# A change to a kernel

A Trainium2 kernel in Tile for eight cores. Each change is traced through the code before it is run; then its result is given, and at the end why.

## The inputs

From the reference program:

~~~python
D_MODEL = 1024
BATCH = 1
SEQ = 1024
DEPTH = 1
EPS = 1e-6
POOL_WINDOWS = (2, 4, 8, 16)
N_POOL_GROUPS = len(POOL_WINDOWS)
POOL_WIDTH = D_MODEL // 2
POOL_GC = POOL_WIDTH // N_POOL_GROUPS
HEAD_DIM = 64
N_Q_HEADS = (D_MODEL // 2) // HEAD_DIM
N_KV_HEADS = 2
GROUP = N_Q_HEADS // N_KV_HEADS
ATTN_WIDTH = N_Q_HEADS * HEAD_DIM
KV_WIDTH = N_KV_HEADS * HEAD_DIM
WINDOW = 128
BLOCK = 128
NEG_INF = -1e30
ROPE_THETA = 500000.0
ROT_DIM = HEAD_DIM // 4
N_BRANCHES = 2
GATE_WIDTH = N_BRANCHES * D_MODEL
IN_SPLITS = (POOL_WIDTH, POOL_WIDTH + ATTN_WIDTH, POOL_WIDTH + ATTN_WIDTH + KV_WIDTH,
             POOL_WIDTH + ATTN_WIDTH + 2 * KV_WIDTH)
IN_WIDTH = POOL_WIDTH + ATTN_WIDTH + 2 * KV_WIDTH + GATE_WIDTH
D_FF = 4 * D_MODEL
kernel_name = "hybrid_pool_swa_sink_gated_block"
_drawn_inputs = setup_float32
def setup_float32(seed: int = 0) -> dict:
    key = jax.random.key(0)
    ks = jax.random.split(key, 16)
    nrm = jax.random.normal
    f32 = jnp.float32
    def gain(k):
        return 1.0 + 0.1 * nrm(k, (DEPTH, D_MODEL), f32)
    return {
        "x": nrm(ks[0], (BATCH, SEQ, D_MODEL), f32),
        "g_mix_pre": gain(ks[1]),
        "w_in": nrm(ks[2], (DEPTH, D_MODEL, IN_WIDTH), f32) * D_MODEL ** -0.5,
        "b_in": 0.02 * nrm(ks[3], (DEPTH, IN_WIDTH), f32),
        "w_pool": nrm(ks[4], (DEPTH, N_POOL_GROUPS, POOL_GC, POOL_GC), f32) * POOL_GC ** -0.5,
        "pool_scale": 1.0 + 0.1 * nrm(ks[5], (DEPTH, POOL_WIDTH), f32),
        "attn_sinks": 0.5 * nrm(ks[6], (DEPTH, N_Q_HEADS), f32),
        "w_branch_pool": nrm(ks[7], (DEPTH, POOL_WIDTH, D_MODEL), f32) * POOL_WIDTH ** -0.5,
        "w_branch_attn": nrm(ks[8], (DEPTH, ATTN_WIDTH, D_MODEL), f32) * ATTN_WIDTH ** -0.5,
        "w_out": nrm(ks[9], (DEPTH, D_MODEL, D_MODEL), f32) * D_MODEL ** -0.5,
        "g_mix_post": gain(ks[10]),
        "g_mlp_pre": gain(ks[11]),
        "w_up": nrm(ks[12], (DEPTH, D_MODEL, D_FF), f32) * D_MODEL ** -0.5,
        "w_down": nrm(ks[13], (DEPTH, D_FF, D_MODEL), f32) * D_FF ** -0.5,
        "g_mlp_post": gain(ks[14]),
    }
def setup_float32(seed=0):
    import zlib
    import numpy as np
    out = dict(_drawn_inputs(seed))
    spreads = {}
    factors = {'b_in': 3.3, 'attn_sinks': 8.0}
    for name, (base, spread) in spreads.items():
        noise = np.random.default_rng([zlib.crc32(name.encode()), seed]).standard_normal(out[name].shape)
        drawn = base * np.exp(spread * noise) if base else spread * noise
        out[name] = __import__('jax').numpy.asarray(drawn.astype(out[name].dtype))
    for name, factor in factors.items():
        out[name] = (out[name] * factor).astype(out[name].dtype)
    return out
def setup_inputs():
    return {k: jnp.asarray(v).astype(jnp.bfloat16) for k, v in setup_float32(0).items()}
~~~

## The kernel

This version passes the check below. Lines that stand in the diff are not repeated here, as marked.

~~~python
import numpy as np
import ml_dtypes
from concourse import mybir
import concourse.bass as bass
from concourse.libnrt import logical_to_physical_core_id, get_dma_mask_from_physical, PhysicalAddress
BF = mybir.dt.bfloat16
F32 = mybir.dt.float32
ALU = mybir.AluOpType
ACTF = mybir.ActivationFunctionType
D = 1024
EPS = 1e-6
NEG = -1e30
# ... lines 13 to 18 stand in the diff
def _tables():
    pos = np.arange(1024, dtype=np.float32)
# ... lines 21 to 46 stand in the diff
    ph = logical_to_physical_core_id(lg, arm.node_id_4 & 1, trn_type="TRN2")
    pa = PhysicalAddress.from_phys(ph)
    return pa, get_dma_mask_from_physical(arm.pa.phys, ph)
def _first8(mask):
    bits = [e for e in range(16) if mask >> e & 1][-8:]
    return sum(1 << e for e in bits)
def kernel(tc, ins, outs):
    nc = tc.nc
    out = outs[0]
    G = [list(range(8))]
    POOL, SP, PE = mybir.EngineType.Pool, mybir.EngineType.SP, mybir.EngineType.PE
    rope_np, tab_np = _tables()
    rope_d = nc.inline_tensor(rope_np, name="rope_tab")
    tab_d = nc.inline_tensor(tab_np, name="core_tab")
    id_d = nc.inline_tensor(np.eye(128).astype(ml_dtypes.bfloat16), name="ident_tab")
    with (
        tc.tile_pool(name="w", bufs=1) as wp,
        tc.tile_pool(name="a", bufs=1) as ap,
        tc.tile_pool(name="ps", bufs=8, space=bass.MemoryType.PSUM) as psp,
    ):
        def bank(dt=F32):
            n = 512 if dt == F32 else 1024
# ... lines 69 to 163 stand in the diff
            def send(arm, rank, dst, src, sem, mask_of=lambda m: m):
                pa, m = _peer(arm, rank)
                cc.remote_dma(dst, src, remote_sem=cc.sems[sem], pid=pa.pnc, routing_id=pa.rid, dma_engine_mask=mask_of(m))
            def pair_exchange(dst, src, sem):
# ... lines 168 to 356 stand in the diff
            nc.gpsimd.tensor_tensor(xg, xs[:], gmlp[:], op=ALU.mult)
            COLS = ((0, 512), (512, 256), (768, 256))
            ssm = T("ssm", [128, 4], F32)
# ... lines 360 to 367 stand in the diff
            r1 = T("r1", [128, 1], F32)
# ... lines 369 to 377 stand in the diff
                sl = slice(q4 * 256, q4 * 256 + 256)
                nc.vector.scalar_tensor_tensor(x2b[:, sl], mg[:, sl], r1[:], xg[:, sl], op0=ALU.mult, op1=ALU.add)
                tb = bank(BF)
                for k in range(2):
# ... lines 382 to 388 stand in the diff
            nc.vector.tensor_tensor(x2, x2, xs[:], op=ALU.add)
            msq = T("msq", [128, 1], F32)
            e4 = T("e4", [128, 1], F32)
            nc.scalar.activation(junk[:], x2, ACTF.Square, scale=1.0 / 32, accum_out=msq[:])
# ... lines 393 to 400 stand in the diff
                    w = wup[g * 2 + e // 2]
                    for k in range(8):
                        nc.tensor.matmul(b[:, e * 128:(e + 1) * 128], lhsT=w[:, k, (e % 2) * 128:(e % 2) * 128 + 128], rhs=x2T[:, who, k, :], start=(k == 0), stop=(k == 7))
                rl = rls[:, who * 4 + g, :]
                nc.scalar.activation(rl, b[:], ACTF.Relu)
                nc.vector.tensor_tensor(ffT[:, who, 4 * g:4 * g + 4, :].rearrange("p e r -> p (e r)"), rl, rl, op=ALU.mult)
            for who, g in ((0, 0), (0, 1), (0, 2), (1, 0), (0, 3), (1, 1), (1, 2), (1, 3)):
                up(who, g)
            def down(b, who, c0, cn, last=True):
                for f in range(16):
                    nc.tensor.matmul(b[:, 0:cn], lhsT=ffT[:, who, f, :], rhs=wdn[f // 2][:, f % 2, c0:c0 + cn], start=(f == 0), stop=(last and f == 15))
            for hf in range(2):
# ... lines 413 to 419 stand in the diff
                b = bank()
                down(b, 0, c0, cn, last=False)
                nc.tensor.matmul(b[:, 0:cn], lhsT=ident[:], rhs=frecv[:, c0:c0 + cn], start=False, stop=True)
                nc.scalar.activation(junk[:, c0:c0 + cn], b[:, 0:cn], ACTF.Square, scale=1.0 / 32, accum_out=ssf[:, ci:ci + 1])
                nc.vector.tensor_tensor(fg[:, c0:c0 + cn], b[:, 0:cn], gfin[:, c0:c0 + cn], op=ALU.mult)
            rf = T("rf", [128, 1], F32)
            nc.vector.scalar_tensor_tensor(ssf[:, 3:4], ssf[:, 0:1], e4[:], ssf[:, 1:2], op0=ALU.add, op1=ALU.add)
            nc.vector.tensor_tensor(rf[:], ssf[:, 3:4], ssf[:, 2:3], op=ALU.add)
            nc.gpsimd.tensor_tensor(rf[:], rf[:], nhalf[:], op=ALU.pow)
            for hf in range(2):
                sl = slice(hf * 512, (hf + 1) * 512)
                nc.vector.scalar_tensor_tensor(fin[:, sl], fg[:, sl], rf[:], x2[:, sl], op0=ALU.mult, op1=ALU.add)
            orow = out[0].rearrange("(r p) f -> r p f", p=128)
# ... lines 433 to 444 stand in the diff
~~~

## The check

Each version is built for the chip and then run in the instruction-level simulator with its race detector on. The run must end, and the outputs must be finite and agree with the reference within bounds. A version can fail by a data race, a semaphore race, a deadlock, NaN or inf, wrong values, a read of memory that it has not written, or a refusal by the build. The simulator fills memory that was never written with NaN and refuses most reads of bytes that still belong to an earlier tile. Tile gives a tile its slot at its first write; tiles of one tag take their slots in the order in which the code first writes them, while other ready work may be reordered; a deadlock over slots is found when the kernel is built.

## Change 1, to the kernel above

~~~diff
--- before.py
+++ after.py
@@ -13,6 +13,12 @@
 def input_shard_spec():
     return {
         "x": (None, ("core_a", "core_b", "hbm"), None),
+        "w_pool": (None, "hbm", None, None),
+        "pool_scale": (None, "hbm"),
+        "attn_sinks": (None, "hbm"),
+        "w_branch_pool": (None, None, "hbm"),
+        "w_branch_attn": (None, None, "hbm"),
+        "w_out": (None, "hbm", None),
         "w_up": (None, None, "hbm"),
         "w_down": (None, "hbm", None),
     }
@@ -21,26 +27,31 @@
     inv = np.float32(500000.0) ** (-np.arange(0, 16, 2, dtype=np.float32) / np.float32(16))
     ang = pos[:, None] * inv[None, :].astype(np.float32)
     c, s = np.cos(ang), np.sin(ang)
-    rope = np.concatenate([c, c, -s, s], axis=1).astype(np.float32)
+    rows = np.concatenate([c, c, -s, s], axis=1).astype(np.float32).reshape(8, 128, 32)
+    rope = np.zeros((8, 128, 64), dtype=np.float32)
     q = np.arange(128)[:, None]
     k = np.arange(128)[None, :]
-    m_own = np.where(k <= q, 0.0, NEG)
-    tab = np.zeros((8, 128, 1280), dtype=np.float32)
+    tab = np.zeros((8, 128, 960), dtype=np.float32)
     src = np.arange(128)
     for core in range(8):
-        m_prev = np.where((k > q) & (core > 0), 0.0, NEG)
-        tab[core, :, 0:128] = m_prev
-        tab[core, :, 128:256] = m_own
-        for g, w in enumerate((2, 4, 8, 16)):
-            t = core * 128 + np.arange(128)
-            cnt = np.minimum(t + 1, w).astype(np.float32)
-            so = core * 128 + src
-            own = ((so[:, None] <= t[None, :]) & (so[:, None] > t[None, :] - w)) / cnt[None, :]
-            own = own - np.eye(128)
-            sp = so - 128
-            prev = ((sp[:, None] > t[None, :] - w) & (sp[:, None] >= 0)) / cnt[None, :]
-            tab[core, :, 256 + g * 128:384 + g * 128] = own
-            tab[core, :, 768 + g * 128:896 + g * 128] = prev
+        tab[core, :, 128:256] = np.where(k <= q, 0.0, NEG)
+        for who in range(2):
+            blk = core ^ who
+            rope[core, :, who * 32:who * 32 + 32] = rows[blk]
+            tab[core, :, who * 256:who * 256 + 128] = np.where((k > q) & (blk > 0), 0.0, NEG)
+            for g in range(2):
+                w = (2, 4, 8, 16)[2 * (core % 2) + g]
+                t = blk * 128 + np.arange(128)
+                cnt = np.minimum(t + 1, w).astype(np.float32)
+                so = blk * 128 + src
+                own = ((so[:, None] <= t[None, :]) & (so[:, None] > t[None, :] - w)) / cnt[None, :]
+                own = own - np.eye(128)
+                sp = so - 128
+                prev = ((sp[:, None] > t[None, :] - w) & (sp[:, None] >= 0)) / cnt[None, :]
+                o = 384 + (who * 2 + g) * 128
+                tab[core, :, o:o + 128] = own
+                o = 896 + (who * 2 + g) * 16
+                tab[core, :, o:o + 16] = prev[:, 0:16]
     return rope, tab.astype(ml_dtypes.bfloat16)
 def _peer(arm, rank):
     lg = arm.logical - arm.logical % 8 + rank
@@ -69,95 +80,78 @@
             return psp.tile([128, n], dt, name="bank", tag="bank")
         def T(name, shape, dt=BF):
             return ap.tile(shape, dt, name=name)
+        def W(name, shape, dt=BF, tag=None):
+            return wp.tile(shape, dt, name=name, tag=tag or name)
         issued = []
-        def load(dst, src, depth=3):
+        def after(d, name, reason):
+            tc.add_manual_dep(d.ins, name, mybir.DependencyInfo(mybir.DependencyClass.Sync, mybir.DependencyReason.DATA), reason=reason)
+        def load(dst, src, depth=3, behind=None):
             d = nc.sync.dma_start(out=dst, in_=src)
             if len(issued) >= depth:
-                tc.add_manual_dep(d.ins, issued[-depth].ins.name, mybir.DependencyInfo(mybir.DependencyClass.Sync, mybir.DependencyReason.DATA), reason="pace")
+                after(d, issued[-depth].ins.name, "pace")
+            if behind is not None:
+                after(d, behind.ins.name, "behind")
             issued.append(d)
         xs = T("xs", [128, D])
         ident = T("ident", [128, 128])
-        load(xs[:], ins["x"][0, :, :])
-        load(ident[:], id_d[:, :])
+        grow = T("grow", [8, 128])
+        load(xs[:], ins["x"][0, :, :], depth=9)
+        load(grow[:], ins["g_mix_pre"][0].rearrange("(k p) -> k p", p=128), depth=9)
+        load(ident[:], id_d[:, :], depth=9)
+        warm0 = T("warm0", [128, 512])
+        nc.vector.memset(warm0[:], 0.0)
         nhalf = T("nhalf", [128, 1], F32)
         nc.vector.memset(nhalf[:], -0.5)
         warm = T("warm", [128, 1], F32)
         nc.scalar.activation(warm[:], nhalf[:], ACTF.Exp)
         win = ins["w_in"][0].rearrange("(k p) c -> p k c", p=128)
-        wkv = wp.tile([128, 8, 256], BF, name="wkv", tag="wkv")
-        load(wkv[:], win[:, :, 1024:1280])
-        vecs = T("vecs", [128, 128])
-        brow = T("brow", [128, 1280])
+        wkvf = W("wkvf", [128, 8, 2, 2, 64])
+        load(wkvf[:].rearrange("p k t h d -> p k (t h d)"), win[:, :, 1024:1280], depth=9)
+        pid = nc.sync.partition_id()
+        hb = pid % 2
+        wqkv = W("wqkv", [128, 8, 384])
+        load(wqkv[:, :, 0:256], win[:, :, bass.ds(hb * 256 + 512, 256)], depth=9)
+        gpid = nc.gpsimd.partition_id()
+        ghb = gpid % 2
+        vecs = T("vecs", [16, 128])
+        brow = T("brow", [128, 640])
         e0 = T("e0", [128, 128])
         nc.vector.memset(vecs[:], 0.0)
         nc.vector.memset(brow[:], 0.0)
         nc.vector.memset(e0[:], 0.0)
         nc.vector.memset(e0[0:1, :], 1.0)
-        nc.gpsimd.dma_start(out=vecs[0:8, :], in_=ins["g_mix_pre"][0].rearrange("(k p) -> k p", p=128))
-        nc.gpsimd.dma_start(out=vecs[16:20, :], in_=ins["pool_scale"][0].rearrange("(k p) -> k p", p=128))
-        nc.gpsimd.dma_start(out=brow[0:1, :], in_=ins["b_in"][0:1, 0:1280])
-        sink = T("sink", [128, 8])
+        bin1 = ins["b_in"]
+        nc.gpsimd.dma_start(out=brow[0:1, 256:384].rearrange("a (t d) -> a t d", t=2), in_=bin1[0:1, 1024:1280].rearrange("a (t h d) -> a t h d", t=2, h=2)[:, :, bass.ds(ghb, 1), :].rearrange("a t h d -> a t (h d)"))
+        nc.gpsimd.dma_start(out=brow[0:1, 0:256], in_=bin1[0:1, bass.ds(ghb * 256 + 512, 256)])
+        nc.gpsimd.dma_start(out=brow[0:1, 384:640], in_=bin1[0:1, bass.ds(ghb * 256, 256)])
+        sink = T("sink", [128, 4])
         nc.gpsimd.dma_start(out=sink[:], in_=ins["attn_sinks"][0].partition_broadcast(128))
-        pid = nc.sync.partition_id()
-        hb = pid % 2
-        rope = T("rope", [128, 32], F32)
-        load(rope[:], rope_d[:][bass.ds(pid * 128, 128), :])
-        bgrow = T("bgrow", [8, 128])
-        load(bgrow[:], ins["b_in"][0].rearrange("(k p) -> k p", p=128)[bass.ds(hb * 8 + 10, 8), :])
-        wu = wp.tile([128, 8, 512], BF, name="wu", tag="wu")
-        for i in range(2):
-            load(wu[:, 4 * i:4 * i + 4, :], win[:, 4 * i:4 * i + 4, 0:512])
-        wq = wp.tile([128, 8, 512], BF, name="wq", tag="wq")
-        for i in range(2):
-            load(wq[:, 4 * i:4 * i + 4, :], win[:, 4 * i:4 * i + 4, 512:1024])
-        tab = T("tab", [128, 1280])
-        wg = wp.tile([128, 8, 1024], BF, name="wg", tag="wg")
-        for i in range(4):
-            load(wg[:, :, 256 * i:256 * i + 256], win[:, :, bass.ds(hb * 1024 + 1280 + 256 * i, 256)])
-            if i == 0:
-                load(tab[:], tab_d[:][bass.ds(pid, 1), :, :].rearrange("a p c -> p (a c)"))
-        wpool = wp.tile([128, 4, 128], BF, name="wpool")
-        load(wpool[:], ins["w_pool"][0].rearrange("g c d -> c g d"))
-        wbp = wp.tile([128, 4, 1024], BF, name="wbp", tag="wbp")
-        wba = wp.tile([128, 4, 1024], BF, name="wba", tag="wba")
-        for t, nm in ((wbp, "w_branch_pool"), (wba, "w_branch_attn")):
-            for i in range(2):
-                load(t[:, :, 512 * i:512 * i + 512], ins[nm][0].rearrange("(k p) c -> p k c", p=128)[:, :, 512 * i:512 * i + 512])
-        gpost = T("gpost", [128, D])
-        load(gpost[:], ins["g_mix_post"][0].partition_broadcast(128))
-        gmlp = T("gmlp", [128, D])
-        load(gmlp[:], ins["g_mlp_pre"][0].partition_broadcast(128))
-        wo = wp.tile([128, 8, 1024], BF, name="wo")
-        for i in range(4):
-            load(wo[:, 2 * i:2 * i + 2, :], ins["w_out"][0].rearrange("(k p) c -> p k c", p=128)[:, 2 * i:2 * i + 2, :])
-        wup = []
-        for i in range(8):
-            t = wp.tile([128, 8, 256], BF, name=f"wup{i}")
-            load(t[:], ins["w_up"][0].rearrange("(k p) c -> p k c", p=128)[:, :, 256 * i:256 * i + 256])
-            wup.append(t)
-        gfin = T("gfin", [128, D])
-        load(gfin[:], ins["g_mlp_post"][0].partition_broadcast(128))
-        wdn = []
-        for i in range(8):
-            t = wp.tile([128, 2, 1024], BF, name=f"wdn{i}")
-            load(t[:], ins["w_down"][0].rearrange("(k p) c -> p k c", p=128)[:, 2 * i:2 * i + 2, :])
-            wdn.append(t)
-        mask = tab[:, 0:256]
-        band_o = tab[:, 256:768].rearrange("p (g r) -> p g r", g=4)
-        band_p = tab[:, 768:1280].rearrange("p (g r) -> p g r", g=4)
-        own = T("own", [128, 896])
-        prevh = T("prevh", [128, 896])
+        nc.gpsimd.dma_start(out=vecs[0:2, :], in_=ins["pool_scale"][0].rearrange("(k p) -> k p", p=128))
+        brows = bin1[0].rearrange("(k p) -> k p", p=128)
+        for t in range(2):
+            nc.gpsimd.dma_start(out=vecs[8 + 4 * t:12 + 4 * t, :], in_=brows[bass.ds(ghb * 4 + 10 + 8 * t, 4), :])
+        wu = W("wu", [128, 8, 256], tag="wu")
+        load(wu[:], win[:, :, bass.ds(hb * 256, 256)], depth=3)
+        rope = T("rope", [128, 2, 32], F32)
+        load(rope[:].rearrange("p a b -> p (a b)"), rope_d[:][bass.ds(pid, 1), :, :].rearrange("a p c -> p (a c)"), depth=3)
+        big = T("big", [128, 2, 704])
+        prevh = T("prevh", [128, 2, 448])
         hT = T("hT", [128, 2, 8, 128])
-        tho = T("tho", [128, 2, 8, 128])
-        th = T("th", [128, 2, 8, 128])
+        yp = T("yp", [128, 2, 2, 128])
+        ypr = T("ypr", [128, 2, 2, 128])
+        ya = T("ya", [128, 2, 2, 128])
+        yar = T("yar", [128, 2, 2, 128])
+        mpart = T("mpart", [128, D])
+        mrecv = T("mrecv", [128, D])
         x2T = T("x2T", [128, 2, 8, 128])
         frecv = T("frecv", [128, D])
         every = T("every", [128, 7, D])
+        tho = T("tho", [128, 2, 8, 128])
         with (
             tc.collective(
                 replica_groups=G,
-                shared_outs=[prevh[:], hT[:, 1], th[:], x2T[:, 1], frecv[:], every[:]],
-                sems=12,
+                shared_outs=[prevh[:], hT[:, 1], ypr[:], yar[:], mrecv[:], x2T[:, 1], frecv[:], every[:]],
+                sems=16,
             ) as cc,
             tc.manual_schedule(engines={PE}),
         ):
@@ -168,189 +162,238 @@
                 for arm in tc.SwitchCoreId([POOL], n=256):
                     send(arm, (arm.logical % 8) ^ 1, dst, src, sem)
                 cc.wait_inc(cc.sems[sem], 16, acquire=[dst])
-            nsink = T("nsink", [128, 8], F32)
-            vb = bank(BF)
-            nc.tensor.transpose(vb[:, 0:128], vecs[:], ident[:])
-            nc.tensor.transpose(vb[:, 128:136], bgrow[:], ident[0:8, 0:8])
-            vt = T("vt", [128, 20], F32)
-            bgh = T("bgh", [128, 8], F32)
-            gT = vt[:, 0:8]
-            pscT = vt[:, 16:20]
+            wb = bank()
+            for _ in range(10):
+                nc.tensor.matmul(wb[:], lhsT=warm0[:, 0:128], rhs=warm0[:], start=True, stop=True)
+            gb = bank(BF)
+            nc.tensor.transpose(gb[:, 0:8], grow[:], ident[0:8, 0:8])
+            gT = T("gT", [128, 8], F32)
+            nc.vector.tensor_copy(gT[:], gb[:, 0:8])
             xh = T("xh", [128, D])
-            junk = xh
+            junk = T("junk", [128, D])
             ss0 = T("ss0", [128, 2], F32)
             r0 = T("r0", [128, 1], F32)
             nc.scalar.activation(junk[:, 0:512], xs[:, 0:512], ACTF.Square, scale=1.0 / 32, accum_out=ss0[:, 0:1])
             nc.vector.scalar_tensor_tensor(junk[:, 512:1024], xs[:, 512:1024], 1.0 / D, xs[:, 512:1024], op0=ALU.mult, op1=ALU.mult, accum_out=ss0[:, 1:2])
             nc.vector.scalar_tensor_tensor(r0[:], ss0[:, 0:1], EPS, ss0[:, 1:2], op0=ALU.add, op1=ALU.add)
             nc.gpsimd.tensor_tensor(r0[:], r0[:], nhalf[:], op=ALU.pow)
-            nc.vector.tensor_copy(vt[:], vb[:, 0:20])
-            nc.vector.tensor_scalar(bgh[:], vb[:, 128:136], 0.5, None, op0=ALU.mult)
-            for hf in range(2):
-                nc.vector.tensor_scalar(xh[:, hf * 512:hf * 512 + 512], xs[:, hf * 512:hf * 512 + 512], r0[:], None, op0=ALU.mult)
+            for q4 in range(4):
+                sl = slice(q4 * 256, q4 * 256 + 256)
+                nc.vector.tensor_scalar(xh[:, sl], xs[:, sl], r0[:], None, op0=ALU.mult)
                 tb = bank(BF)
-                for k in range(4):
-                    kk = hf * 4 + k
+                for k in range(2):
+                    kk = q4 * 2 + k
                     nc.tensor.transpose(tb[:, k * 128:(k + 1) * 128], xh[:, kk * 128:(kk + 1) * 128], ident[:])
-                if hf == 0:
-                    nc.vector.tensor_tensor(
-                        hT[:, 0, 0:4, :], tb[:, 0:512].rearrange("p (k r) -> p k r", k=4),
-                        gT[:, 0:4].unsqueeze(2).to_broadcast([128, 4, 128]), op=ALU.mult)
+                if q4 % 2 == 0:
+                    hlast = nc.vector.tensor_tensor(
+                        hT[:, 0, 2 * q4:2 * q4 + 2, :], tb[:, 0:256].rearrange("p (k r) -> p k r", k=2),
+                        gT[:, 2 * q4:2 * q4 + 2].unsqueeze(2).to_broadcast([128, 2, 128]), op=ALU.mult)
                 else:
-                    for k in range(4):
-                        nc.scalar.activation(hT[:, 0, 4 + k, :], tb[:, k * 128:(k + 1) * 128], ACTF.Copy, scale=gT[:, 4 + k:5 + k])
+                    for k in range(2):
+                        kk = q4 * 2 + k
+                        hlast = nc.scalar.activation(hT[:, 0, kk, :], tb[:, k * 128:(k + 1) * 128], ACTF.Copy, scale=gT[:, kk:kk + 1])
             pair_exchange(hT[:, 1], hT[:, 0], 0)
-            def proj(w, ncol, boff):
-                b = bank()
-                for k in range(8):
-                    nc.tensor.matmul(b[:, 0:ncol], lhsT=hT[:, 0, k, :], rhs=w[:, k, :], start=(k == 0), stop=False)
-                nc.tensor.matmul(b[:, 0:ncol], lhsT=e0[:], rhs=brow[:, boff:boff + ncol], start=False, stop=True)
-                return b
-            C16 = rope[:, 0:16].unsqueeze(1)
-            S16 = rope[:, 16:32].unsqueeze(1)
-            def rotary(dst, src, nh, nm):
-                ta = T(f"ra{nm}", [128, nh, 16], F32)
-                tb_ = T(f"rb{nm}", [128, nh, 16], F32)
-                nc.vector.tensor_tensor(ta[:], src[:, :, 0:16], C16.to_broadcast([128, nh, 16]), op=ALU.mult)
-                nc.vector.tensor_tensor(tb_[:, :, 0:8], src[:, :, 8:16], S16[:, :, 0:8].to_broadcast([128, nh, 8]), op=ALU.mult)
-                nc.vector.tensor_tensor(tb_[:, :, 8:16], src[:, :, 0:8], S16[:, :, 8:16].to_broadcast([128, nh, 8]), op=ALU.mult)
-                for d_ in dst:
-                    nc.vector.tensor_tensor(d_, ta[:], tb_[:], op=ALU.add)
-            kvb = proj(wkv, 256, 1024)
-            kd = T("kd", [128, 2, 2, 64])
-            ksrc = kvb[:, 0:128].rearrange("p (h d) -> p h d", h=2)
-            for dup in range(2):
-                nc.scalar.copy(kd[:, :, dup, 16:64], ksrc[:, :, 16:64])
-            rotary([kd[:, :, 0, 0:16], kd[:, :, 1, 0:16]], ksrc, 2, "k")
-            nc.scalar.copy(own[:, 256:384], kvb[:, 128:256])
+            wg = W("wg", [128, 8, 2, 512], tag="wg")
+            tab = T("tab", [128, 960])
+            for t in range(2):
+                for i in range(2):
+                    load(wg[:, :, t, 256 * i:256 * i + 256], win[:, :, bass.ds(hb * 512 + 1280 + 1024 * t + 256 * i, 256)], behind=hlast if t == 0 else None)
+                if t == 0:
+                    load(tab[:], tab_d[:][bass.ds(pid, 1), :, :].rearrange("a p c -> p (a c)"))
+            wpool = W("wpool", [128, 2, 128])
+            load(wpool[:], ins["w_pool"][0].rearrange("g c d -> c g d"))
+            wbp = W("wbp", [128, 4, 512], tag="wbp")
+            wba = W("wba", [128, 4, 512], tag="wba")
+            for t, nm in ((wbp, "w_branch_pool"), (wba, "w_branch_attn")):
+                src = ins[nm][0].rearrange("(k p) c -> p k c", p=128)
+                load(t[:, 0:2, :], src[:, bass.ds(hb * 2, 2), :])
+                load(t[:, 2:4, :], src[:, bass.ds(2 - hb * 2, 2), :])
+            wo = W("wo", [128, 4, 1024])
+            for i in range(2):
+                load(wo[:, 2 * i:2 * i + 2, :], ins["w_out"][0].rearrange("(k p) c -> p k c", p=128)[:, 2 * i:2 * i + 2, :])
+            gpost = T("gpost", [128, D])
+            load(gpost[:], ins["g_mix_post"][0].partition_broadcast(128))
+            gmlp = T("gmlp", [128, D])
+            load(gmlp[:], ins["g_mlp_pre"][0].partition_broadcast(128))
+            wup = []
+            for i in range(8):
+                t = W(f"wup{i}", [128, 8, 256])
+                load(t[:], ins["w_up"][0].rearrange("(k p) c -> p k c", p=128)[:, :, 256 * i:256 * i + 256])
+                wup.append(t)
+            gfin = T("gfin", [128, D])
+            load(gfin[:], ins["g_mlp_post"][0].partition_broadcast(128))
+            wdn = []
+            for i in range(8):
+                t = W(f"wdn{i}", [128, 2, 1024])
+                load(t[:], ins["w_down"][0].rearrange("(k p) c -> p k c", p=128)[:, 2 * i:2 * i + 2, :])
+                wdn.append(t)
+            band_o = tab[:, 384:896].rearrange("p (w g r) -> p w g r", w=2, g=2)
+            band_p = tab[:, 896:960].rearrange("p (w g r) -> p w g r", w=2, g=2)
+            vhb = nc.vector.partition_id() % 2
+            nc.vector.tensor_copy(
+                wqkv[:, :, 256:384].rearrange("p k (t d) -> p k t d", t=2),
+                wkvf[:, :, :, bass.ds(vhb, 1), :].rearrange("p k t h d -> p k t (h d)"))
+            qn = T("qn", [128, 2, 6, 64])
+            def proj(who):
+                A, B = bank(), bank()
+                for b, w, c0, cn, o in ((A, wqkv, 256, 128, 256), (A, wqkv, 0, 256, 0), (B, wu, 0, 256, 0)):
+                    bo = c0 if w is wqkv else 384
+                    for k in range(8):
+                        nc.tensor.matmul(b[:, o:o + cn], lhsT=hT[:, who, k, :], rhs=w[:, k, c0:c0 + cn], start=(k == 0), stop=False)
+                    nc.tensor.matmul(b[:, o:o + cn], lhsT=e0[:], rhs=brow[:, bo:bo + cn], start=False, stop=True)
+                src = A[:, 0:320].rearrange("p (h d) -> p h d", h=5)
+                C16 = rope[:, who, 0:16].unsqueeze(1)
+                S16 = rope[:, who, 16:32].unsqueeze(1)
+                ta = T(f"ra{who}", [128, 5, 16], F32)
+                tb_ = T(f"rb{who}", [128, 5, 16], F32)
+                nc.scalar.copy(qn[:, who, 0:5, 16:64], src[:, :, 16:64])
+                nc.scalar.copy(big[:, who, 384:448], A[:, 320:384])
+                nc.vector.tensor_tensor(ta[:], src[:, :, 0:16], C16.to_broadcast([128, 5, 16]), op=ALU.mult)
+                nc.vector.tensor_tensor(tb_[:, :, 0:8], src[:, :, 8:16], S16[:, :, 0:8].to_broadcast([128, 5, 8]), op=ALU.mult)
+                nc.vector.tensor_tensor(tb_[:, :, 8:16], src[:, :, 0:8], S16[:, :, 8:16].to_broadcast([128, 5, 8]), op=ALU.mult)
+                nc.vector.tensor_tensor(qn[:, who, 0:5, 0:16], ta[:], tb_[:], op=ALU.add)
+                nc.vector.tensor_copy(qn[:, who, 5, :], qn[:, who, 4, :])
+                nc.scalar.copy(big[:, who, 448:704], B[:, 0:256])
+            def qk_transpose(who):
+                tb = bank(BF)
+                for c in range(3):
+                    nc.tensor.transpose(tb[:, c * 128:(c + 1) * 128], qn[:, who, 2 * c:2 * c + 2, :].rearrange("p h d -> p (h d)"), ident[:])
+                nc.vector.tensor_copy(big[:, who, 0:384], tb[:, 0:384])
+            vt = T("vt", [128, 16], F32)
+            pscT = vt[:, 0:2]
+            bgh = T("bgh", [128, 8], F32)
+            def gates(who, t):
+                b = bank()
+                for e in range(4):
+                    for k in range(8):
+                        nc.tensor.matmul(b[:, e * 128:(e + 1) * 128], lhsT=wg[:, k, t, e * 128:(e + 1) * 128], rhs=hT[:, who, k, :], start=(k == 0), stop=(k == 7))
+                for e in range(4):
+                    nc.scalar.activation(tho[:, who, t * 4 + e, :], b[:, e * 128:(e + 1) * 128], ACTF.Tanh, bias=bgh[:, t * 4 + e:t * 4 + e + 1], scale=0.5)
+            proj(0)
+            proj(1)
+            vb = bank(BF)
+            nc.tensor.transpose(vb[:, 0:16], vecs[:], ident[0:16, 0:16])
+            qk_transpose(0)
+            nc.vector.tensor_copy(vt[:], vb[:, 0:16])
+            nc.vector.tensor_scalar(bgh[:], vb[:, 8:16], 0.5, None, op0=ALU.mult)
+            nsink = T("nsink", [128, 4], F32)
             nc.vector.tensor_scalar(nsink[:], sink[:], -1.0, None, op0=ALU.mult)
-            ub = proj(wu, 512, 0)
-            nc.scalar.copy(own[:, 384:896], ub[:])
-            ktb = bank(BF)
-            for kv in range(2):
-                nc.tensor.transpose(ktb[:, kv * 128:(kv + 1) * 128], kd[:, kv].rearrange("p a d -> p (a d)"), ident[:])
-            nc.vector.tensor_copy(own[:, 0:256], ktb[:, 0:256])
+            gates(0, 0)
+            qk_transpose(1)
             for arm in tc.SwitchCoreId([POOL], n=256):
-                send(arm, (arm.logical + 1) % 8, prevh[:], own[:], 1, _first8)
-            cc.wait_inc(cc.sems[1], 8, acquire=[prevh[:]])
-            qb = proj(wq, 512, 512)
-            qn = T("qn", [128, 8, 64])
-            qsrc = qb[:].rearrange("p (h d) -> p h d", h=8)
-            nc.scalar.copy(qn[:, :, 16:64], qsrc[:, :, 16:64])
-            rotary([qn[:, :, 0:16]], qsrc, 8, "q")
-            def gates(who, g):
-                b = bank()
-                for e in range(4):
-                    ee = g * 4 + e
-                    for k in range(8):
-                        nc.tensor.matmul(b[:, e * 128:(e + 1) * 128], lhsT=wg[:, k, ee * 128:(ee + 1) * 128], rhs=hT[:, who, k, :], start=(k == 0), stop=(k == 7))
-                for e in range(4):
-                    ee = g * 4 + e
-                    nc.scalar.activation(tho[:, who, ee, :], b[:, e * 128:(e + 1) * 128], ACTF.Tanh, bias=bgh[:, ee:ee + 1], scale=0.5)
-            gates(0, 0)
-            qT = T("qT", [128, 4, 128])
-            qtb = bank(BF)
-            for c in range(4):
-                nc.tensor.transpose(qtb[:, c * 128:(c + 1) * 128], qn[:, 2 * c:2 * c + 2, :].rearrange("p h d -> p (h d)"), ident[:])
-            nc.vector.tensor_copy(qT[:], qtb[:, 0:512].rearrange("p (c r) -> p c r", c=4))
-            gates(0, 1)
-            mid = wp.tile([128, 2, 8, 256], BF, name="mid", tag="wq")
-            P = mid[:, 0]
-            pT = mid[:, 1].rearrange("p h (c r) -> p h c r", c=2)
-            mid2 = wp.tile([128, 4096], BF, name="mid2", tag="wu")
-            diag = mid2[:, 0:1024].rearrange("p (h r) -> p h r", h=8)
+                r = arm.logical % 8
+                near, far = (1, 0) if r % 2 == 0 else (0, 1)
+                send(arm, (r + 2) % 8, prevh[:, far], big[:, 1 - far, 256:704], 1, _first8)
+                send(arm, r, prevh[:, near], big[:, 1 - near, 256:704], 1)
+            cc.wait_inc(cc.sems[1], 24, acquire=[prevh[:]])
+            gates(1, 0)
+            P = T("P", [128, 2, 4, 256])
+            pT = T("pT", [128, 2, 4, 2, 128])
+            diag = T("diag", [128, 2, 4, 128])
             mx = T("mx", [128, 8], F32)
             negm = T("negm", [128, 8], F32)
             den = T("den", [128, 8], F32)
             esk = T("esk", [128, 8], F32)
             rec = T("rec", [128, 8], F32)
-            svs = []
-            for pr in range(2):
+            OWN = (128, 0)
+            for who in range(2):
+                svs = []
                 for j in range(2):
                     sb = bank()
                     sv = sb[:].rearrange("p (h k) -> p h k", h=2)
-                    nc.tensor.matmul(sv, lhsT=ident[:], rhs=mask.unsqueeze(1).to_broadcast([128, 2, 256]), start=True, stop=False)
-                    svs.append((pr, j, sv))
-            for pr, j, sv in svs:
-                lo = j * 64
-                for i in range(2):
-                    h = 4 * pr + 2 * i + j
-                    nc.tensor.matmul(sv[:, i, 128:256], lhsT=qT[lo:lo + 64, h // 2, :], rhs=own[lo:lo + 64, pr * 128:pr * 128 + 128], start=False, stop=False)
-                    nc.tensor.matmul(sv[:, i, 0:128], lhsT=qT[lo:lo + 64, h // 2, :], rhs=prevh[lo:lo + 64, pr * 128:pr * 128 + 128], start=False, stop=(i == 1))
-            for pr, j, sv in svs:
-                h0 = 4 * pr + j
-                hs = slice(h0, h0 + 3, 2)
-                nc.vector.tensor_reduce(mx[:, hs], sv, mybir.AxisListType.X, ALU.max)
-                nc.vector.scalar_tensor_tensor(negm[:, hs], mx[:, hs], -0.125, nsink[:, hs], op0=ALU.mult, op1=ALU.min)
-                for i in range(2):
-                    h = h0 + 2 * i
-                    nc.scalar.activation(P[:, h, :], sv[:, i, :], ACTF.Exp, bias=negm[:, h:h + 1], scale=0.125, accum_out=den[:, h:h + 1])
-            for g in range(2):
-                hs = slice(4 * g, 4 * g + 4)
-                nc.vector.tensor_tensor(esk[:, hs], negm[:, hs], nsink[:, hs], op=ALU.subtract)
+                    nc.tensor.matmul(sv, lhsT=ident[:], rhs=tab[:, who * 128:who * 128 + 256].unsqueeze(1).to_broadcast([128, 2, 256]), start=True, stop=False)
+                    svs.append(sv)
+                for j, sv in enumerate(svs):
+                    lo = j * 64
+                    o, p_ = OWN[who], 128 - OWN[who]
+                    for i in range(2):
+                        nc.tensor.matmul(sv[:, i, o:o + 128], lhsT=big[lo:lo + 64, who, i * 128:i * 128 + 128], rhs=big[lo:lo + 64, who, 256:384], start=False, stop=False)
+                        nc.tensor.matmul(sv[:, i, p_:p_ + 128], lhsT=big[lo:lo + 64, who, i * 128:i * 128 + 128], rhs=prevh[lo:lo + 64, who, 0:128], start=False, stop=(i == 1))
+                for j, sv in enumerate(svs):
+                    hs = slice(who * 4 + j, who * 4 + j + 3, 2)
+                    nc.vector.tensor_reduce(mx[:, hs], sv, mybir.AxisListType.X, ALU.max)
+                    nc.vector.scalar_tensor_tensor(negm[:, hs], mx[:, hs], -0.125, nsink[:, j:j + 3:2], op0=ALU.mult, op1=ALU.min)
+                    for i in range(2):
+                        h = 2 * i + j
+                        w4 = who * 4 + h
+                        nc.scalar.activation(P[:, who, h, :], sv[:, i, :], ACTF.Exp, bias=negm[:, w4:w4 + 1], scale=0.125, accum_out=den[:, w4:w4 + 1])
+                hs = slice(4 * who, 4 * who + 4)
+                nc.vector.tensor_tensor(esk[:, hs], negm[:, hs], nsink[:], op=ALU.subtract)
                 nc.scalar.activation(esk[:, hs], esk[:, hs], ACTF.Exp)
                 nc.vector.tensor_tensor(den[:, hs], den[:, hs], esk[:, hs], op=ALU.add)
                 nc.vector.reciprocal(rec[:, hs], den[:, hs])
                 nc.vector.tensor_tensor(
-                    diag[:, hs, :], ident[:].unsqueeze(1).to_broadcast([128, 4, 128]),
+                    diag[:, who], ident[:].unsqueeze(1).to_broadcast([128, 4, 128]),
                     rec[:, hs].unsqueeze(2).to_broadcast([128, 4, 128]), op=ALU.mult)
             db = bank()
-            for g in range(4):
-                nc.tensor.matmul(db[:, g * 128:(g + 1) * 128], lhsT=own[:, 384 + g * 128:512 + g * 128], rhs=band_o[:, g, :], start=True, stop=False)
-                nc.tensor.matmul(db[:, g * 128:(g + 1) * 128], lhsT=prevh[:, 384 + g * 128:512 + g * 128], rhs=band_p[:, g, :], start=False, stop=True)
-            dT = T("dT", [128, 4, 128])
-            nc.vector.tensor_copy(dT[:], db[:].rearrange("p (g r) -> p g r", g=4))
-            gates(1, 0)
+            dbv = db[:].rearrange("p (w g r) -> p w g r", w=2, g=2)
+            for who in range(2):
+                for g in range(2):
+                    us = 448 + g * 128
+                    nc.tensor.matmul(dbv[:, who, g, :], lhsT=big[:, who, us:us + 128], rhs=band_o[:, who, g, :], start=True, stop=False)
+                    nc.tensor.matmul(dbv[:, who, g, 0:16], lhsT=prevh[:, who, us - 256:us - 128], rhs=band_p[:, who, g, :], start=False, stop=True)
+            dT = T("dT", [128, 2, 2, 128])
+            nc.scalar.copy(dT[:], dbv)
+            gates(0, 1)
             mb = bank()
-            for g in range(4):
-                nc.tensor.matmul(mb[:, g * 128:(g + 1) * 128], lhsT=wpool[:, g, :], rhs=dT[:, g, :], start=True, stop=True)
-            ypT = T("ypT", [128, 4, 128])
-            nc.vector.tensor_tensor(ypT[:], mb[:].rearrange("p (g r) -> p g r", g=4), pscT.unsqueeze(2).to_broadcast([128, 4, 128]), op=ALU.mult)
+            mbv = mb[:].rearrange("p (w g r) -> p w g r", w=2, g=2)
+            for g in range(2):
+                nc.tensor.matmul(mbv[:, :, g, :], lhsT=wpool[:, g, :], rhs=dT[:, :, g, :], start=True, stop=True)
+            for who in range(2):
+                nc.vector.tensor_tensor(yp[:, who], mbv[:, who], pscT.unsqueeze(2).to_broadcast([128, 2, 128]), op=ALU.mult)
+            pair_exchange(ypr[:], yp[:], 2)
             gates(1, 1)
-            for arm in tc.SwitchCoreId([POOL], n=256):
-                r = arm.logical % 8
-                send(arm, r ^ 1, th[:, r % 2], tho[:, 1], 2)
-                send(arm, r, th[:, r % 2], tho[:, 0], 2)
-            cc.wait_inc(cc.sems[2], 32, acquire=[th[:]])
-            for h2 in range(4):
-                tb = bank()
-                for i in range(2):
-                    for c in range(2):
-                        h = h2 * 2 + i
-                        nc.tensor.matmul(tb[:, (i * 2 + c) * 128:(i * 2 + c + 1) * 128], lhsT=P[:, h, c * 128:(c + 1) * 128], rhs=diag[:, h, :], start=True, stop=True)
-                cp = nc.vector.tensor_copy if h2 % 2 == 0 else nc.scalar.copy
-                cp(pT[:, 2 * h2:2 * h2 + 2].rearrange("p h c r -> p (h c r)"), tb[:])
-            mT = T("mT", [128, 8, 128])
-            tp = mid2[:, 2048:4096].bitcast(F32).rearrange("p (h c) -> p h c", h=2)
-            ta = wp.tile([128, 2, 512], F32, name="ta", tag="wkv")
-            def branch(src, wgt, hf):
+            for who in range(2):
+                for h2 in range(2):
+                    tb = bank()
+                    for i in range(2):
+                        for c in range(2):
+                            h = h2 * 2 + i
+                            nc.tensor.matmul(tb[:, (i * 2 + c) * 128:(i * 2 + c + 1) * 128], lhsT=P[:, who, h, c * 128:(c + 1) * 128], rhs=diag[:, who, h, :], start=True, stop=True)
+                    cp = nc.vector.tensor_copy if h2 == 0 else nc.scalar.copy
+                    cp(pT[:, who, 2 * h2:2 * h2 + 2].rearrange("p h c r -> p (h c r)"), tb[:])
+            ob = bank()
+            obv = ob[:].rearrange("p (w c r) -> p w c r", w=2, c=2)
+            for who in range(2):
+                oc = OWN[who] // 128
+                for h in range(4):
+                    lo = (h % 2) * 64
+                    o = obv[lo:lo + 64, who, h // 2, :]
+                    nc.tensor.matmul(o, lhsT=prevh[:, who, 128:192], rhs=pT[:, who, h, 1 - oc, :], start=True, stop=False)
+                    nc.tensor.matmul(o, lhsT=big[:, who, 384:448], rhs=pT[:, who, h, oc, :], start=False, stop=True)
+                cp = nc.vector.tensor_copy if who == 0 else nc.scalar.copy
+                cp(ya[:, who], obv[:, who])
+            pair_exchange(yar[:], ya[:], 3)
+            mT = T("mT", [128, 2, 4, 128])
+            tp = T("tp", [128, 2, 512], F32)
+            ta = T("tat", [128, 2, 512], F32)
+            def branch(y, yr, wgt, who):
                 b = bank()
                 for e in range(4):
-                    ee = hf * 4 + e
                     for k in range(4):
-                        nc.tensor.matmul(b[:, e * 128:(e + 1) * 128], lhsT=wgt[:, k, ee * 128:(ee + 1) * 128], rhs=src[:, k, :], start=(k == 0), stop=(k == 3))
+                        rhs = y[:, who, k, :] if k < 2 else yr[:, 1 - who, k - 2, :]
+                        nc.tensor.matmul(b[:, e * 128:(e + 1) * 128], lhsT=wgt[:, k, e * 128:(e + 1) * 128], rhs=rhs, start=(k == 0), stop=(k == 3))
                 return b
-            def gated(dst, b, s, hf):
-                nc.vector.scalar_tensor_tensor(dst[:, hf, :], th[:, s, hf * 4:hf * 4 + 4, :].rearrange("p e r -> p (e r)"), 1.0, b[:], op0=ALU.add, op1=ALU.mult)
-            pb = [branch(ypT, wbp, 0)]
-            ob = bank()
-            for h in range(8):
-                lo = (h % 2) * 64
-                vs = 256 + (h // 4) * 64
-                o = ob[lo:lo + 64, (h // 2) * 128:(h // 2) * 128 + 128]
-                nc.tensor.matmul(o, lhsT=prevh[:, vs:vs + 64], rhs=pT[:, h, 0, :], start=True, stop=False)
-                nc.tensor.matmul(o, lhsT=own[:, vs:vs + 64], rhs=pT[:, h, 1, :], start=False, stop=True)
-            yaT = T("yaT", [128, 4, 128])
-            nc.scalar.copy(yaT[:], ob[:].rearrange("p (c r) -> p c r", c=4))
-            pb.append(branch(ypT, wbp, 1))
+            def gated(dst, b, t, who):
+                nc.vector.scalar_tensor_tensor(dst[:, who, :], tho[:, who, t * 4:t * 4 + 4, :].rearrange("p e r -> p (e r)"), 1.0, b[:], op0=ALU.add, op1=ALU.mult)
+            for who in (1, 0):
+                gated(tp, branch(yp, ypr, wbp, who), 0, who)
+            for who in (1, 0):
+                gated(ta, branch(ya, yar, wba, who), 1, who)
+                nc.vector.tensor_tensor(mT[:, who].rearrange("p e r -> p (e r)"), tp[:, who, :], ta[:, who, :], op=ALU.add)
             for hf in range(2):
-                gated(tp, pb[hf], 0, hf)
-            for hf in range(2):
-                b = branch(yaT, wba, hf)
-                gated(ta, b, 1, hf)
-                nc.vector.tensor_tensor(mT[:, hf * 4:hf * 4 + 4, :].rearrange("p e r -> p (e r)"), tp[:, hf, :], ta[:, hf, :], op=ALU.add)
+                sl = slice(hf * 512, hf * 512 + 512)
+                b = bank()
+                for k in range(4):
+                    nc.tensor.matmul(b[:], lhsT=mT[:, 1, k, :], rhs=wo[:, k, sl], start=(k == 0), stop=(k == 3))
+                if hf == 0:
+                    nc.scalar.copy(mpart[:, sl], b[:])
+                else:
+                    nc.scalar.copy(mpart[:, 512:768], b[:, 0:256])
+                    nc.vector.tensor_copy(mpart[:, 768:1024], b[:, 256:512])
+                pair_exchange(mrecv[:, sl], mpart[:, sl], 4 + hf)
             gg = T("gg", [128, D])
-            xgmg = wp.tile([128, 2, D], F32, name="xgmg", tag="wg")
+            xgmg = T("xgmg", [128, 2, D], F32)
             xg = xgmg[:, 0, :]
             mg = xgmg[:, 1, :]
             nc.gpsimd.tensor_tensor(gg[:], gpost[:], gmlp[:], op=ALU.mult)
@@ -360,8 +403,9 @@
             mixs = []
             for ci, (c0, cn) in enumerate(COLS):
                 b = bank()
-                for k in range(8):
-                    nc.tensor.matmul(b[:, 0:cn], lhsT=mT[:, k, :], rhs=wo[:, k, c0:c0 + cn], start=(k == 0), stop=(k == 7))
+                for k in range(4):
+                    nc.tensor.matmul(b[:, 0:cn], lhsT=mT[:, 0, k, :], rhs=wo[:, k, c0:c0 + cn], start=(k == 0), stop=False)
+                nc.tensor.matmul(b[:, 0:cn], lhsT=ident[:], rhs=mrecv[:, c0:c0 + cn], start=False, stop=True)
                 nc.scalar.activation(junk[:, c0:c0 + cn], b[:, 0:cn], ACTF.Square, scale=1.0 / 32, accum_out=ssm[:, ci:ci + 1])
                 nc.vector.tensor_tensor(mg[:, c0:c0 + cn], b[:, 0:cn], gg[:, c0:c0 + cn], op=ALU.mult)
                 mixs.append(b)
@@ -369,9 +413,9 @@
             nc.vector.scalar_tensor_tensor(ssm[:, 3:4], ssm[:, 0:1], 4 * EPS, ssm[:, 1:2], op0=ALU.add, op1=ALU.add)
             nc.vector.tensor_tensor(r1[:], ssm[:, 3:4], ssm[:, 2:3], op=ALU.add)
             nc.gpsimd.tensor_tensor(r1[:], r1[:], nhalf[:], op=ALU.pow)
-            xff = wp.tile([128, 2, D], F32, name="xff", tag="wq")
+            xff = T("xff", [128, 2, D], F32)
             x2 = xff[:, 0, :]
-            late = wp.tile([128, 4, D], BF, name="late", tag="wbp")
+            late = T("late", [128, 3, D])
             fpart, fin = late[:, 1, :], late[:, 2, :]
             x2b = late[:, 0, :]
             for q4 in range(4):
@@ -382,7 +426,7 @@
                     kk = q4 * 2 + k
                     nc.tensor.transpose(tb[:, k * 128:(k + 1) * 128], x2b[:, kk * 128:(kk + 1) * 128], ident[:])
                 nc.scalar.copy(x2T[:, 0, 2 * q4:2 * q4 + 2, :].rearrange("p k r -> p (k r)"), tb[:, 0:256])
-            pair_exchange(x2T[:, 1], x2T[:, 0], 3)
+            pair_exchange(x2T[:, 1], x2T[:, 0], 6)
             for ci, (c0, cn) in enumerate(COLS):
                 sl = slice(c0, c0 + cn)
                 nc.vector.scalar_tensor_tensor(x2[:, sl], mixs[ci][:, 0:cn], r1[:], gpost[:, sl], op0=ALU.mult, op1=ALU.mult)
@@ -393,8 +437,9 @@
             nc.vector.tensor_scalar(msq[:], msq[:], EPS, None, op0=ALU.add)
             nc.vector.tensor_tensor(e4[:], msq[:], msq[:], op=ALU.mult)
             nc.vector.tensor_scalar(e4[:], e4[:], EPS, None, op0=ALU.mult)
-            ffT = wp.tile([128, 2, 16, 128], BF, name="ffT", tag="wu")
-            rls = wp.tile([128, 8, 512], BF, name="rls", tag="wba")
+            mlp = W("mlp", [128, 8192], tag="wg")
+            ffT = mlp[:, 0:4096].rearrange("p (w f r) -> p w f r", w=2, f=16)
+            rls = mlp[:, 4096:8192].rearrange("p (g c) -> p g c", g=8)
             def up(who, g):
                 b = bank()
                 for e in range(4):
@@ -413,7 +458,7 @@
                 b = bank()
                 down(b, 1, hf * 512, 512)
                 nc.scalar.copy(fpart[:, hf * 512:(hf + 1) * 512], b[:])
-            pair_exchange(frecv[:], fpart, 4)
+            pair_exchange(frecv[:], fpart, 7)
             fg = xff[:, 1, :]
             ssf = T("ssf", [128, 4], F32)
             for ci, (c0, cn) in enumerate(COLS):
@@ -433,12 +478,12 @@
             for arm in tc.SwitchCoreId([POOL, SP], n=256):
                 r = arm.logical % 8
                 if r:
-                    send(arm, 0, every[:, r - 1, :], fin, 4 + r)
+                    send(arm, 0, every[:, r - 1, :], fin, 7 + r)
                 else:
                     for hf in range(2):
                         sl = slice(hf * 512, (hf + 1) * 512)
                         nc.sync.dma_start(out=orow[0, :, sl], in_=fin[:, sl])
                     for rr in (2, 1, 4, 3, 5, 6, 7):
                         _, m = _peer(arm, rr)
-                        cc.wait_inc(cc.sems[4 + rr], bin(m).count("1"), acquire=[every[:, rr - 1, :]])
+                        cc.wait_inc(cc.sems[7 + rr], bin(m).count("1"), acquire=[every[:, rr - 1, :]])
                         nc.sync.dma_start(out=orow[rr], in_=every[:, rr - 1, :])
~~~

### Trace

1. Hunks in order.
 - Shard spec: six weights are now split over "hbm".
 - Tables: rope becomes [8,128,64], tab becomes [8,128,960].
 - Loads: `wkvf`, `wqkv`, a half-width `wu`, new `big`, `yp/ypr/ya/yar`, `mpart/mrecv`; shared_outs and sems=16.
 - Front end: warm matmuls on `wb`, `gb`, quarter-wise `hT`, `junk` apart from `xh`.
 - Later loads: half-width `wg`, `wbp`, `wba`, `wo`.
 - Projections for both blocks; halo on sem 1 with 24; attention and pooling for `who` in 0, 1; exchanges on sems 2 and 3.
 - Output projection with `mpart` on sems 4 and 5.
 - Tail: `xgmg`, `xff`, `late` move to own tiles; `mlp` on tag "wg"; sems 6, 7 and 7+r.

2. Does the halo carry the right block? For r=0, `near, far = (1, 0)`: `prevh[:,1]` gets its own `big[:,0]` (block 0, which precedes block 1), and core 2 gets `prevh[:,0]` from core 0's `big[:,1]` (block 1, which precedes block 2). For r=3, `(0, 1)`: `prevh[:,0]` gets `big[:,1]` (block 2), and core 5 gets `prevh[:,1]` from `big[:,0]` (block 3, preceding core 5's who=1 block 4). For r=6, core 0 receives block 7; its mask is filled with `NEG` by `blk > 0` and its band is zeroed by `sp >= 0`. The blocks agree.

3. Is the count of 24 met by one set only? `_first8` gives eight increments from the far core and the self send gives 16; the old `th` wait of 32 used the same 16 for a self send. All 24 are needed and sem 1 is used once. The mask width towards `(r + 2) % 8` comes from a library call that is not printed. The indices 0 to 7 and 8 to 14 fit in 16.

4. Do the columns line up? `A` holds q at 0:256, k at 256:320, v at 320:384; `src` takes five heads, and `qn[:, who, 5]` duplicates k. Three transposes give q in `big` 0:256 and k twice in 256:384; v is at 384:448, u at 448:704. Sent from 256, these become 0:128, 128:192, 192:448 in `prevh`; reads use `0:128`, `128:192` and `us - 256` = 192. Biases follow: `bo` is 256, 0, 384, matching the three `brow` DMAs. Gate bias rows end at 10+4+8+4 = 26 = 3328/128, so they are in bounds.

5. Are masks and bands consistent? who=0 reads tab 0:256 (prev, own) and who=1 reads 128:384 (own, prev); `OWN = (128, 0)` matches, and `1 - oc` picks the other half of `pT`. Cutting prev to 16 columns loses nothing, since w is at most 16 and only targets below 15 reach back.

6. Could a PSUM group lose a sum? In `A`, the group at 256 is complete before the second start clears bits; the PSUM page says that only bits are cleared, not data. In `dbv`, each 16-column add follows its own start with no other start between. `mbv[:, :, g, :]` groups are single matmuls. Nothing is lost.

7. Does the mixer algebra hold? `rhs = y[:, who, k, :] if k < 2 else yr[:, 1 - who, k - 2, :]`: the peer's who=1 is this core's who=0. Rows of `wbp` are loaded own half first (`hb * 2`), then `2 - hb * 2`. `wo` holds the 512 rows of these gated columns; the peer's part arrives in `mrecv` and is added through `ident`. This is complete.

8. Can PE order wait in a ring? The send of `hT` needs only transposes before `proj(0)`; the halo send needs `qk_transpose(1)`, earlier than attention; `mpart` is made before its receiver is read. `wb` has no reader and is released after its writers. At the end `mixs` holds three of eight banks, as before. `wg` is last read in `gates(1, 1)`, before `mlp` is written. No ring appears.

9. Same-bank readers: `ob` is copied for who=0 while PE has who=1 still to write, and `b` is copied by ScalarE and VectorE. Tile orders same-bank accesses of two engines within a tensor, so this is slower but not a collision.

10. Does it still fit? Many aliases vanish: `P`, `pT`, `diag`, `tp`, `tat`, `xgmg`, `xff`, `late` are now `T(...)` tiles, each with its own name as tag in `ap`, bufs=1. Before, bytes per partition in `wp`: 4096+8192+8192+16384+1024+8192+8192+16384+32768+32768 = 136192. `ap` before: about 63872 plus small tiles. Total 200064, about 195.4 KiB.

11. After, `wp`: wkvf 4096, wqkv 6144, wu 4096, wg 16384, wpool 512, wbp 4096, wba 4096, wo 8192, wup 32768, wdn 32768; sum 113152.

12. After, `ap`:
 - xs 2048, ident 256, grow 256, warm0 1024, vecs 256, brow 1280, e0 256, rope 256: 5632.
 - big 2816, prevh 1792, hT 4096, four y tiles 4096, mpart and mrecv 4096, x2T 4096, frecv 2048, every 14336, tho 4096: 41472, running 47104.
 - xh and junk 4096, tab 1920, three gains 6144, qn 1536: 60800.
 - P 4096, pT 4096, diag 2048, dT 1024, mT 2048, tp 4096, tat 4096: 82304.
 - gg 2048, xgmg 8192, xff 8192, late 6144, rotary scratch 1280: 108160.
 
 Together 221312, plus some twenty small tiles: about 216.1 KiB or a little more.

13. What is the limit? The Trainium skill's SBUF page gives 224 KiB active on trn2, less 16 KiB of DMA-descriptor scratch: about 208 KiB. The sum exceeds that by more than 8,300 bytes before small tiles. Could lifetimes rescue it? Slots are shared among tiles of one tag; the only remaining share is `mlp` on "wg", already counted once. Both pools are open throughout. The kernel issues gpsimd DMAs, so the scratch is in use. Only a builder that hands out more than about 208 KiB would accept it, and no printed line shows that.

14. Weighing: data flow, semaphore counts, banks and order close. The one open fault is the space sum, which would be met at build time, before any execution. It is forecast that the build refuses for lack of SBUF; should space be granted, the riskiest access is the `prevh` read from core r-2, closed by `cc.wait_inc(cc.sems[1], 24, ...)`.

Verdict before the run: the build refuses it (chance of passing: 40 in 100).

### Result

The version was refused by the build.

~~~text
ValueError: Not enough space for pool "a" with 106.28125 kb per partition, max_allocated=0 in MemoryType.SB. There was 97.34375 kb per partition left
Pool allocated at kernel.py:88
~~~

## Trying a fix

Steps 10 to 13 found it. The message's 106.28125 kb is the demand of pool "a" and 97.34375 kb is what remains for it: short by 9152 bytes. `late` (6144) and `tat` (4096) fit the dead slots of `wqkv` and `wkvf` exactly.

~~~diff
--- before.py
+++ after.py
@@ -367,5 +367,5 @@
             mT = T("mT", [128, 2, 4, 128])
             tp = T("tp", [128, 2, 512], F32)
-            ta = T("tat", [128, 2, 512], F32)
+            ta = W("tat", [128, 2, 512], F32, tag="wkvf")
             def branch(y, yr, wgt, who):
                 b = bank()
@@ -416,5 +416,5 @@
             xff = T("xff", [128, 2, D], F32)
             x2 = xff[:, 0, :]
-            late = T("late", [128, 3, D])
+            late = W("late", [128, 3, D], tag="wqkv")
             fpart, fin = late[:, 1, :], late[:, 2, :]
             x2b = late[:, 0, :]
~~~

Pool "a" falls by 10240 bytes to 98592, against 99680 available, and pool "w" does not grow. `tat` waits for the copy out of `wkvf`, and `late` for the matmuls of `proj(1)`. Both precede the new first writes without depending on them, so no slot ring should form. The main risk is a race or wrong value elsewhere in this large change, which the refusal kept from being run. Chance of passing: 82 in 100.

The patched version passed the check.

The run confirms that the freed 10240 bytes are enough, and that nothing the refusal had hidden fails the check; the patched version was not run on a chip. The patch cures the fault. It gives up no part of the change and adds no order that matters, since the data already orders both first writes after the old slots' last reads. `tp`, also 4096 bytes, could have taken the slot of `wu`.

## Why change 1 failed

With `bufs=1`, every tag holds a slot of its own for the whole kernel, and `T(...)` makes each name a tag in pool "a". The Trainium skill's SBUF page leaves roughly 208 KiB for both pools. Before the change, `P`, `pT`, `diag`, `xgmg`, `xff` and others borrowed dead weight slots in pool "w" through tags such as `"wq"`, `"wu"` and `"wg"`, and `junk` shared `xh`; that borrowing kept the kernel within the limit.

On a chip. The build refuses this version, so no program exists and nothing reaches a chip.

The trace in hindsight. The forecast of a refusal was right. Steps 11, 12 and 13 decided it, and they hold. Step 1 mislabels two loads as half-width: `wg` still holds 1024 columns, now 512 from each branch, and `wo` is halved in rows and keeps its 1024 columns; step 11 counts both at their right size.

The result settles step 13's open doubt whether the builder would hand out the full 224 KiB: it did not. Step 3's mask width rested on an unprinted library call; it does not touch this failure, and the patched version passed with the count of 24 unchanged.

To carry over. When a change moves tiles off shared tags onto tags of their own, add up both pools in bytes per partition, with small tiles padded, against about 208 KiB, since each new tag in a `bufs=1` pool holds its space for the whole kernel.
